# A change to a kernel

A Trainium2 kernel in raw Bass. Each change is traced through the code before it is run; then its result is given, and at the end why.

## The inputs

From the reference program:

~~~python
D_MODEL = 2048
BATCH = 1
SEQ = 512
DEPTH = 1
Q_BLOCK = 128
HEAD_WIDTH = 128
MLA_HEADS = (D_MODEL // 2) // HEAD_WIDTH
MLA_NOPE_DIM = 128
MLA_ROPE_DIM = 64
MLA_V_DIM = 128
MLA_QK_DIM = MLA_NOPE_DIM + MLA_ROPE_DIM
MLA_Q_RANK = 768
MLA_KV_RANK = 512
MLA_WIDTH = MLA_HEADS * MLA_V_DIM
FOX_HEADS = (D_MODEL // 2) // HEAD_WIDTH
FOX_HEAD_DIM = HEAD_WIDTH
FOX_WIDTH = FOX_HEADS * FOX_HEAD_DIM
D_MIX = MLA_WIDTH + FOX_WIDTH
ROPE_THETA = 10000.0
NORM_EPS = 1e-6
IN_SPLITS = (MLA_Q_RANK, MLA_KV_RANK, MLA_ROPE_DIM, MLA_WIDTH,
             FOX_WIDTH, FOX_WIDTH, FOX_WIDTH, FOX_HEADS, FOX_WIDTH)
D_IN = (MLA_Q_RANK + MLA_KV_RANK + MLA_ROPE_DIM + MLA_WIDTH
        + 4 * FOX_WIDTH + FOX_HEADS)
D_MIX_2 = D_MODEL
RMS_EPS = 1e-6
NEG_INF = -1e30
TINY = 1e-30
WIDTH_A = D_MIX_2 // 2
HEAD_DIM_A = 128
N_HEADS_A = WIDTH_A // HEAD_DIM_A
N_KV_A = 2
GROUP_A = N_HEADS_A // N_KV_A
KV_A = N_KV_A * HEAD_DIM_A
CMP_BLOCK = 32
CMP_STRIDE = 16
CMP_HIDDEN = 256
def setup_inputs(seed=0):
    out = dict(first_inputs(seed))
    for name, value in second_inputs(seed + 1).items():
        if name != "x":
            out[name + "_2"] = value
    return out
def setup_inputs(seed=0):
    import zlib
    import numpy as np
    out = dict(_drawn_inputs(seed))
    spreads = {}
    factors = {'g_q_latent': 8.0,
     'g_kv_latent': 7.053,
     'g_post': 4.019,
     'cmp_k_w1_2': 3.95,
     'cmp_k_w2_2': 3.97,
     'cmp_k_pos_2': 8.0,
     'cmp_v_pos_2': 6.965,
     'sinks_2': 27.795,
     'norm_g_2': 8.0,
     'final_g_2': 32.801}
    for name, (base, spread) in spreads.items():
        noise = np.random.default_rng([zlib.crc32(name.encode()), seed]).standard_normal(out[name].shape)
        drawn = base * np.exp(spread * noise) if base else spread * noise
        out[name] = __import__('jax').numpy.asarray(drawn.astype(out[name].dtype))
    for name, factor in factors.items():
        out[name] = (out[name] * factor).astype(out[name].dtype)
    return out
~~~

## The kernel

This version passes the check below. Parts that the changes do not touch are left out, as marked.

~~~python
import math
from contextlib import ExitStack
import concourse.bass as bass
from concourse import mybir
import numpy as np
F32 = mybir.dt.float32
F32R = mybir.dt.float32r
BF16 = mybir.dt.bfloat16
I32 = mybir.dt.int32
ALU = mybir.AluOpType
ACT = mybir.ActivationFunctionType
AX = mybir.AxisListType
S = 512
P = 128
NQ = S // P
D = 2048
KT = D // P
QR_T, KV_T = 6, 4
NHEAD = 8
NPAIR = 8
NCMP, JB = 31, 32
EPS = 1e-6
NEG = -1e30
SLOTS = 4
LEAD = 2
U_MISC = 0
U_FOX = 2
U_GATE = U_FOX + 8 * NHEAD
U_LAT = U_GATE + 16
U_MLA = U_LAT + 20
U_OUT1 = U_MLA + 32
U_CMPIN = U_OUT1 + 32
U_KV = U_CMPIN + 8
U_GA = U_KV + 16
# ... lines 35 to 37 left out
U_A = U_W2 + 3
U_KVB = U_A + 4 * (NHEAD - 1)
U_B = U_KVB + 4
U_OUT2 = U_B + 4 * NPAIR
U_END = U_OUT2 + 32
N_MISC = 0
N_FOX = 1
N_GATE = N_FOX + 4 * NHEAD
N_LAT = N_GATE + 8
N_MLA = N_LAT + 10
N_OUT1 = N_MLA + 28
N_CMPIN = N_OUT1 + 16
N_KV = N_CMPIN + 4
N_GA = N_KV + 8
N_A = N_GA + 1
N_KVB = N_A + 16
N_B = N_KVB + 2
N_OUT2 = N_B + 16
A_FOX, A_MLA, A_A = 0, 8, 16
ROW = [0, 128, 384, 768]
COL = [0, 512, 896, 1152]
CAUSAL = 1280
WROW = [0, 128, 384, 640]
WCOL = [0, 256, 512, 768]
BANDED = 896
EARLY = [0, 1, 2, 3, 4, 5, 8, 9, 6, 12, 13, 14, 15, 10, 11, 7]
NATURAL = list(range(KT))
X_PARTS = [0, 2, 4, 8, 12, KT]
POOL_TILES = 6
MLA_TILES = [6, 4, 4, 3, 3, 6, 4, 4]
FIRST_BANK = {2: 0, 3: 1, 4: 2}
SC_FOX, SC_MLA, SC_A, SC_B = 128 ** -0.5, 192 ** -0.5, 128 ** -0.5, 64 ** -0.5
class At:
    def __init__(self, base, lap=0, per=0):
        self.base, self.lap, self.per = base, lap, per
    def __call__(self, more=0):
        return self.base + more + self.lap * self.per if self.per else self.base + more
    def on(self, more):
        return At(self.base + more, self.lap, self.per)
    def slot(self):
        assert self.per % SLOTS == 0
        return self.base % SLOTS
    def round(self):
        r = self.base // SLOTS
        return r + self.lap * (self.per // SLOTS) if self.per else r
def build(nc, t):
    ctx = ExitStack()
    with ctx:
        _build(nc, t, ctx)
def _build(nc, d, ctx):
# ... lines 88 to 90 left out
    def place(name, shape, dtype=F32, offset=None):
        size = int(np.prod(shape[1:])) * (2 if dtype == BF16 else 4)
        if offset is None:
            offset = at["next"]
            at["next"] = offset + -(-size // 32) * 32
        at[name] = offset
        assert offset + size <= base + arena, (name, offset + size - base - arena)
        return nc.alloc_sbuf_tensor_at(name, shape, dtype, offset=offset)
# ... lines 99 to 104 left out
    rb = place("rb", [P, S])
    y = place("y", [P, S])
    yv = place("yv", [P, S])
    e_t = place("e_t", [P, S])
    gate = place("gate", [P, S])
# ... lines 110 to 112 left out
    ident = place("ident", [P, P])
    ones = place("ones", [P, P])
# ... lines 115 to 119 left out
    nm = place("nm", [P, 16])
    nms = place("nms", [P, 16])
    lsum = place("lsum", [P, 16])
    rinv = place("rinv", [P, 16])
    nsink = place("nsink", [P, 16])
    stage = at["next"]
    acc = place("acc", [P, S], offset=at["prob"])
# ... lines 127 to 129 left out
    def pair(name, shape, offset=None):
        size = 4 * int(np.prod(shape[1:]))
        if offset is None:
            offset = at["next"]
            at["next"] = offset + 2 * size
        return (place(name + "_h", shape, F32R, offset), place(name + "_l", shape, F32R, offset + size))
# ... lines 136 to 172 left out
    def group_kv(g, where):
        return {n: pair(f"{n}{g}", [P, S] if n[0] == "k" else [P, NQ, P], where + 4096 * i)
                for i, n in enumerate(("ks", "kw", "vs", "vw"))}
# ... lines 176 to 191 left out
    xr2 = [place("xr20", [P, S], offset=kv0), place("xr21", [P, S], offset=kv0 + 2048)]
# ... lines 193 to 198 left out
    def c(name, j=0, w=1):
        return cvec[:, cv[name][0] + j:cv[name][0] + j + w]
    def bank(name):
        return ctx.enter_context(nc.psum_tensor(name, [P, S], F32))
    sb = [bank(f"scores{i}") for i in range(4)]
    pj = [bank(f"strip{i}") for i in range(2)]
    po, px = bank("outputs"), bank("odds")
    def sem(name):
        return ctx.enter_context(nc.semaphore(name))
    raw_full = [sem(f"raw_full{s}") for s in range(SLOTS)]
    w_hi, w_lo, w_used = sem("w_hi"), sem("w_lo"), sem("w_used")
# ... lines 210 to 212 left out
    acc_ready, sum_done, ms_done, rs_done, rb_done = (sem("acc_ready"), sem("sum_done"), sem("ms_done"),
                                                      sem("rs_done"), sem("rb_done"))
    y_done, ev_act, r_done = sem("y_done"), sem("ev_act"), sem("r_done")
# ... lines 216 to 220 left out
                                                          sem("ptc_done"), sem("ptc_hi"), sem("ptc_lo"))
    red, tab, lfs, lft, cumd, selc = sem("red"), sem("tab"), sem("lfs"), sem("lft"), sem("cumd"), sem("selc")
    krd, lat_act, cumh = sem("krd"), sem("lat_act"), sem("cumh")
    xn_in, xn_done, xn_out, x_back = sem("xn_in"), sem("xn_done"), sem("xn_out"), sem("x_back")
    xn_in2 = sem("xn_in2")
    gad, hact, hdve, hpe, fin, stored = sem("gad"), sem("hact"), sem("hdve"), sem("hpe"), sem("fin"), sem("stored")
    blk_made, blk_hi, blk_lo, hid_turned = sem("blk_made"), sem("blk_hi"), sem("blk_lo"), sem("hid_turned")
    prescaled, fin_pool = sem("prescaled"), sem("fin_pool")
    scaled = sem("scaled")
    block = ctx.enter_context(nc.Block())
    @block.sync
    def _(sp):
        sp.dma_start(cvec[:, :n], d["cvec"]).then_inc(cvec_in, 16)
        def x_part(i):
            tiles = slice(X_PARTS[i], X_PARTS[i + 1])
            sp.dma_start(o[:, tiles, :], d["xt"][:, tiles, :]).then_inc(x_in[i], 16)
        def first_unit(u):
            sp.dma_start(raw[u][:, :], d["w"][u, :, :]).then_inc(raw_full[u], 16)
        first_unit(0)
        x_part(0)
        first_unit(1)
        x_part(1)
        x_part(2)
        first_unit(2)
        x_part(3)
        first_unit(3)
        x_part(4)
        for dst, name in ((ident, "ident"), (ones, "ones"), (identb, "identb"), (maskd, "maskd"), (maskw, "maskw"),
                          (maskc, "maskc")):
            sp.dma_start(dst[:, :], d[name]).then_inc(consts_in, 16)
        with sp.Fori(1, U_END // SLOTS) as r:
            for s in range(SLOTS):
                sp.wait_ge(w_lo, r * SLOTS + (s + 1 - SLOTS))
                sp.dma_start(raw[s][:, :], d["w"][bass.ds(r * SLOTS + s, 1), :, :].rearrange("a p n -> p (a n)"))\
                  .then_inc(raw_full[s], 16)
        for u in range(U_END // SLOTS * SLOTS, U_END):
            sp.wait_ge(w_lo, u + 1 - SLOTS)
            sp.dma_start(raw[u % SLOTS][:, :], d["w"][u, :, :]).then_inc(raw_full[u % SLOTS], 16)
        by_dve = by_pool = 0
        for i in range(KT):
            if i % 8 in (1, 4, 7):
                by_pool += 1
                sp.wait_ge(fin_pool, by_pool)
                j = by_pool - 1
            else:
                by_dve += 1
                sp.wait_ge(fin, by_dve)
                j = POOL_TILES + by_dve - 1
            sp.dma_start(d["out"][:, j, :], o[:, j, :]).then_inc(stored, 16)
        sp.wait_ge(stored, 16 * KT)
    @block.gpsimd
    def _(g):
        g.dma_start(posi[:, :], d["pos"]).then_inc(pos_in, 16)
        g.memset(acc[:, :], 0.0)
        for j in range(KT):
            g.drain()
            g.wait_ge(sq_done, j + 1)
            g.tensor_tensor(acc[:, :], acc[:, :], sq[j % 2][:, :], ALU.add).then_inc(sq_used, 1)
        g.drain()
        g.nop().then_inc(acc_ready, 1)
        g.wait_ge(x_lo, KT)
        g.dma_start(sel[:, :, :], d["sel"]).then_inc(tri_in, 16)
        g.dma_start(trif[:, :], d["tri"]).then_inc(tri_in, 16)
        g.wait_ge(o_done, 16)
        for j, w in ((0, 4), (4, 4), (8, 4), (12, 2)):
            g.dma_start(x_again[0][:, j:j + w, :], d["xt"][:, j:j + w, :]).then_inc(x_back, 16)
        g.dma_start(x_again[1][:, :, :], d["xt"][:, 14:16, :]).then_inc(x_back, 16)
        g.wait_ge(x_back, 16 * 5)
        for j in range(KT):
            g.wait_ge(scaled, j + 1)
            g.tensor_tensor(o[:, j, :], o[:, j, :], again[j][0][:, again[j][1], :], ALU.add).then_inc(xn_done, 1)
            if j % 4 == 3:
                g.wait_ge(xn_done, j + 1)
                g.dma_start(d["xn"][:, j - 3:j + 1, :], o[:, j - 3:j + 1, :]).then_inc(xn_out, 16)
        g.dma_start(cos2[:, :], d["cos_a"]).then_inc(tab2_in, 16)
        g.dma_start(sin2[:, :], d["sin_a"]).then_inc(tab2_in, 16)
        g.wait_ge(r_done, N_KVB)
        g.dma_start(cos2[:, :], d["cos_b"]).then_inc(tab2_in, 16)
        g.dma_start(sin2[:, :], d["sin_b"]).then_inc(tab2_in, 16)
        g.wait_ge(o_done, 32)
        for j in range(2):
            g.dma_start(xr2[j][:, :], d["xn"][:, j, :]).then_inc(xn_in if j == 0 else xn_in2, 16)
        with g.Fori(0, KT // 2 - 1) as i:
            for j in range(2):
                g.wait_ge(y_done, N_OUT2 + 1 + j + i * 2)
                g.dma_start(xr2[j][:, :], d["xn"][:, bass.ds(2 * i + 2 + j, 1), :].rearrange("p a n -> p (a n)"))\
                 .then_inc(xn_in if j == 0 else xn_in2, 16)
        g.wait_ge(prescaled, POOL_TILES)
        g.wait_ge(rb_done, 6)
        for j in range(POOL_TILES):
            g.tensor_tensor(o[:, j, :], o[:, j, :], rb[:, :], ALU.mult).then_inc(fin_pool, 1)
    def three(pe, out, ah, al, bh, bl, first, last, shared=False):
        pe.matmul(out, ah, bh, start=first, stop=False, skip_group_check=shared)
        pe.matmul(out, ah, bl, start=False, stop=False, skip_group_check=shared)
        return pe.matmul(out, al, bh, start=False, stop=last, skip_group_check=shared)
    def unit(pe, u, tiles, out, first, last, operand=(xh, xl), ready=None, free=None):
        s = u.slot()
        pe.wait_ge(w_lo, u(1))
        if free is not None:
            pe.wait_ge(y_done, free)
        for i, (a, b) in enumerate(tiles):
            if ready is not None:
                pe.wait_ge(ready[0], ready[1] + b + 1)
            cols = slice(128 * a, 128 * a + 128)
            ins = three(pe, out, wh[s][:, cols], wl[s][:, cols], operand[0][:, b, :], operand[1][:, b, :],
                        first and i == 0, last and i == len(tiles) - 1)
        ins.then_inc(w_used, 1)
    def half(pe, u, n_at, h, free, ready=None, into=None):
        unit(pe, u, [(i, 8 * h + i) for i in range(8)], (into or pj[n_at % 2])[:, :], h == 0, h == 1,
             ready=ready, free=free if h == 0 else None)
    def scores(pe, a, terms, last_a=None):
        for t in range(NQ):
            keys = slice(0, P * (t + 1))
            mine = slice(P * t, P * t + P)
            out = sb[t][:, keys]
            for qq, kk in terms:
                three(pe, out, qq[0][:, mine], qq[1][:, mine], kk[0][:, keys], kk[1][:, keys], True, False)
            yield t, out, mine, keys
    def causal(pe, t, a):
        pe.matmul(sb[t][:, P * t:P * t + P], identb[:, :], maskd[:, :], start=False, stop=True).then_inc(s_done, 1)
    def pe_scores(pe, a, terms, forget=False, stacked=None, masks=NQ):
        for t, out, mine, keys in scores(pe, a, terms):
            if stacked is not None:
                pe.matmul(out, stacked[:, mine], kr[0][:, keys], start=False, stop=False)
                pe.matmul(out, stacked[:, mine], kr[1][:, keys], start=False, stop=False)
            if forget:
                pe.matmul(out, selr[:, :], cum[:, keys], start=False, stop=False)
            if t % masks == masks - 1:
                for done in range(t + 1 - masks, t + 1):
                    causal(pe, done, a)
    def pe_turn(pe, a):
        pe.wait_ge(p_norm, a + 1)
        for t in range(NQ):
            for w in range(t, NQ):
                ins = pe.transpose(sb[t][:, P * (w - t):P * (w - t) + P], prob[:, ROW[w] + P * t:ROW[w] + P * t + P],
                                   ident[:, :])
            ins.then_inc(pt_done, 1)
    def pe_out(pe, a, vv, first=True, last=True, outs_done=None):
        if first and outs_done is not None:
            pe.wait_ge(o_done, outs_done)
        for t in range(NQ):
            pe.wait_ge(pt_lo, 4 * a + t + 1)
            cols = slice(COL[t], COL[t] + S - P * t)
            ins = three(pe, po[:, P * t:S], vv[0][:, t, :], vv[1][:, t, :], pth[:, cols], ptl[:, cols],
                        first and t == 0, last and t == NQ - 1)
        if last:
            ins.then_inc(pv_done, 1)
    def pe_turn_v(pe, strip, into=px):
        pe.wait_ge(y_done, strip)
        pe.wait_ge(r_done, strip - 1)
        for t in range(NQ):
            ins = pe.transpose(into[:, P * t:P * t + P], yv[:, P * t:P * t + P], ident[:, :])
        ins.then_inc(vt_done, 1)
    def pe_together(pe, u, n_at, steps, count, order=NATURAL, strips=(0, 1), squares=None):
        for j in steps:
            pe.wait_ge(x_lo, count + j + 1)
            for s in strips:
                at_ = At(u + 2 * (j // 8) + s)
                if j % 8 == 0:
                    pe.wait_ge(w_lo, at_(1))
                if j == 0 and n_at + s >= 2:
                    pe.wait_ge(y_done, n_at + s - 1)
                cols = slice(P * (j % 8), P * (j % 8) + P)
                ins = three(pe, pj[(n_at + s) % 2][:, :], wh[at_.slot()][:, cols], wl[at_.slot()][:, cols],
                            xh[:, order[j], :], xl[:, order[j], :], j == 0, j == KT - 1)
                if j % 8 == 7:
                    ins.then_inc(w_used, 1)
            if squares is not None:
                pe.wait_ge(sq_done, squares + j + 1)
                pe.matmul(px[:, :], ones[:, :], sq[j % 2][:, :], start=j == 0, stop=j == KT - 1).then_inc(sq_used, 1)
    def pe_sum(pe, i):
        pe.wait_ge(acc_ready, i + 1)
        pe.matmul(px[:, :], ones[:, :], acc[:, :], start=True, stop=True).then_inc(sum_done, 1)
    @block.tensor
    def _(pe):
        pe_together(pe, U_MISC, N_MISC, range(KT), 0)
        pe.wait_ge(consts_in, 16 * 6)
        pe_sum(pe, 0)
        half(pe, At(U_FOX + 2), N_FOX + 1, 0, None, into=sb[0])
        half(pe, At(U_FOX + 3), N_FOX + 1, 1, None, into=sb[0])
        half(pe, At(U_FOX + 4), N_FOX + 2, 0, None, into=sb[1])
        pe.wait_ge(lfs, 1)
        for t in range(NQ):
# ... lines 404 to 414 left out
        half(pe, At(U_FOX + 7), N_FOX + 3, 1, None)
        def fox(h, u, n_, last):
            for s in range(8):
                if s == 0:
                    pe.wait_ge(r_done, n_(-1))
                    pe.wait_ge(selc, h + 1)
                    pe_scores(pe, h, [(q, k)], forget=True)
# ... lines 422 to 454 left out
        def pe_mla_scores(a, qq, kk, part):
            pe_scores(pe, a, [(qq, kk)], stacked=qr[part])
        def mla(p, u, n_, steps):
# ... lines 458 to 471 left out
            pe_out(pe, a, va, outs_done=a)
            pe.wait_ge(r_done, n_(-1))
            pe_mla_scores(a + 1, qb, kb, 1)
            if not steps:
# ... lines 476 to 484 left out
            else:
                pe_together(pe, U_OUT1, N_OUT1, range(8, 13), 2 * KT - 6, EARLY)
                pe.wait_ge(r_done, n_(0))
            pe_out(pe, a + 1, vb, outs_done=a + 1)
        n0 = At(N_MLA)
        for s in range(8):
            if s == 1:
                pe.wait_ge(ms_done, 2)
                pe_sum(pe, 2)
            if s == 5:
                pe_turn_v(pe, n0(3))
            mla_unit(s, At(U_MLA), n0, True)
        with pe.Fori(0, 3) as p:
            mla(p, At(U_MLA + 8, p, 8), At(N_MLA + 7, p, 7), True)
        mla(3, At(U_OUT1), At(N_OUT1), False)
        pe_together(pe, U_OUT1, N_OUT1, range(13, KT), 2 * KT - 6, EARLY)
        with pe.Fori(0, KT // 2 - 1) as i:
            for s in range(4):
                half(pe, At(U_OUT1 + 4 + s, i, 4), N_OUT1 + s // 2, s % 2, N_OUT1 + 1 + s // 2 + i * 2)
        pe_sum(pe, 3)
        pe_together(pe, U_CMPIN, N_CMPIN, range(KT), 3 * KT - 6, squares=KT)
        for s in range(4, 8):
            half(pe, At(U_CMPIN + s), N_CMPIN + s // 2, s % 2, None, into=sb[s // 2 - 2])
        with pe.Fori(0, 2) as i:
            for s in range(4):
                half(pe, At(U_KV + s, i, 4), N_KV + s // 2, s % 2, N_KV - 1 + s // 2 + i * 2)
        for s in range(8):
            half(pe, At(U_KV + 8 + s), N_KV + 4 + s // 2, s % 2, N_KV + 3 + s // 2)
            if s in (2, 4, 6):
# ... lines 514 to 518 left out
        def turn_hidden(which):
            pe.wait_ge(gad, which + 1)
            for m in range(2):
                ins = pe.transpose(sb[2 + which][:, 64 * m:64 * m + 64], hid[:, P * m:P * m + P], ident[0:64, 0:64])
            ins.then_inc(hid_turned, 1)
        for which in range(2):
            pe.wait_ge(blk_lo, 2 * which + 2)
            for i in range(8):
                u = At(U_W1 + 8 * which + i)
                pe.wait_ge(w_lo, u(1))
                for a in range(4):
                    j = 4 * i + a
                    cols = slice(256 * a, 256 * a + 256)
                    ins = three(pe, sb[which][0:64, 0:256], blkp[which][0][:, j, :], blkp[which][1][:, j, :],
                                wh[u.slot()][:, cols], wl[u.slot()][:, cols], j == 0, j == JB - 1)
                ins.then_inc(w_used, 1)
                if which and i == 1:
                    turn_hidden(0)
# ... lines 537 to 541 left out
        pe.wait_ge(w_lo, u(1))
        pe.wait_ge(r_done, N_A)
        for which in range(2):
            for m in range(2):
# ... lines 546 to 614 left out
        def b_pair(p, u, n_, steps):
            a = 2 * NHEAD + 16
            pe.wait_ge(r_done, n_(-1))
            b_scores(p)
            if steps:
# ... lines 620 to 644 left out
                                pth[:, cols], ptl[:, cols], hh == 0 and t == 0, hh == 1 and t == NQ - 1, True)
            ins.then_inc(pv_done, 1)
        with pe.Fori(0, NPAIR - 1) as p:
            b_pair(p, At(U_B + 4, p, 4), At(N_B + 2, p, 2), True)
        b_pair(NPAIR - 1, At(U_OUT2), At(N_OUT2), False)
        pe_together(pe, U_OUT2, N_OUT2, range(15, KT), 4 * KT - 6)
        with pe.Fori(0, KT // 2 - 1) as i:
            for s in range(4):
                half(pe, At(U_OUT2 + 4 + s, i, 4), N_OUT2 + s // 2, s % 2, N_OUT2 + 1 + s // 2 + i * 2)
        pe_sum(pe, 4)
    def act_hi(a, u, cols=1024):
        s = u.slot()
        a.wait_ge(raw_full[s], (u.round() + 1) * 16)
        if u.per or u.base >= SLOTS:
            a.wait_ge(w_used, u(1 - SLOTS))
        a.activation(wh[s][:, :cols], raw[s][:, :cols], ACT.Copy).then_inc(w_hi, 1)
    def act_part(a, n_, dst, src):
        a.wait_ge(y_done, n_ + 1)
        a.activation(dst, src, ACT.Copy).then_inc(ev_act, 1)
    def act_part_v(a, turned, dst, src=px):
        a.wait_ge(vt_done, turned)
        a.activation(dst, src[:, :].rearrange("p (t d) -> p t d", t=NQ), ACT.Copy).then_inc(ev_act, 1)
    def act_gate(a, n_, src):
        a.wait_ge(y_done, n_ + 1)
        a.activation(e_t[:, :], src, ACT.Tanh, scale=0.5).then_inc(ev_act, 1)
    def act_exps(a, i, scale):
        a.wait_ge(nm_done, i + 1)
        for t in range(NQ):
            w = P * (t + 1)
            a.activation(prob[:, ROW[t]:ROW[t] + w], sb[t][:, 0:w], ACT.Exp, bias=nms[:, t:t + 1], scale=scale,
                         accum_out=lsum[:, t:t + 1]).then_inc(p_exp, 1)
    def act_turned(a, i):
        for t in range(NQ):
            a.wait_ge(pt_done, 4 * i + t + 1)
            w = S - P * t
            a.activation(pth[:, COL[t]:COL[t] + w], sb[t][:, 0:w], ACT.Copy).then_inc(pt_hi, 1)
    def act_rms(a, i):
        a.wait_ge(ms_done, i + 1)
        a.activation(nrt[:, :], nrm[:, :], ACT.Ln)
        a.drain()
        a.activation(nrt[:, :], nrt[:, :], ACT.Exp, scale=-0.5).then_inc(rs_done, 1)
    @block.scalar
    def _(a):
        a.wait_ge(cvec_in, 16)
        a.activation(nms[:, 0:1], c("invf"), ACT.Copy)
        act_hi(a, At(0))
        act_hi(a, At(1))
        for j in range(KT):
            if j in X_PARTS:
                a.wait_ge(x_in[X_PARTS.index(j)], 16)
            a.activation(xh[:, j, :], o[:, j, :], ACT.Copy, scale=c("g_pre", j)).then_inc(x_hi, 1)
            if j >= 2:
                a.wait_ge(sq_used, j - 1)
# ... lines 698 to 704 left out
        act_rms(a, 0)
        a.wait_ge(y_done, 1)
        a.activation(kr[0][0:64, :], y[0:64, :], ACT.Copy)
        a.activation(kr[0][64:128, :], y[0:64, :], ACT.Copy).then_inc(ev_act, 1)
        act_hi(a, At(7))
        act_part(a, N_FOX, q[0][:, :], y[:, :])
# ... lines 711 to 718 left out
        a.wait_ge(cumd, 1)
        a.activation(cum[0:64, :], px[0:64, :], ACT.Copy, scale=1.0 / SC_FOX).then_inc(cumh, 1)
        act_hi(a, At(9))
        a.wait_ge(krd, 1)
        def act_sel(i, reg):
            a.activation(selr[:, :], sel[:, reg, :].rearrange("p a n -> p (a n)") if not isinstance(reg, int)
                         else sel[:, reg, :], ACT.Copy).then_inc(selc, 1)
        act_sel(0, 0)
        act_hi(a, At(10))
# ... lines 728 to 758 left out
        def two_strips(u, evac):
            act_hi(a, u.on(2))
            act_hi(a, u.on(3))
            evac(0)
            act_hi(a, u.on(4))
            act_hi(a, u.on(5))
            evac(1)
        with a.Fori(0, 2) as i:
            two_strips(At(U_GATE + 8, i, 4), lambda j: act_gate(a, N_GATE + 4 + j + i * 2, y[:, :]))
        def lat_square(n_, src):
            a.wait_ge(y_done, n_ + 1)
            a.activation(e_t[:, :], src, ACT.Square).then_inc(ev_act, 1)
        def lat_hi(tiles):
            for j in tiles:
                g_ = c("g_q", j) if j < QR_T else c("g_kv", j - QR_T)
                a.activation(xh[:, j, :], lat[:, j, :], ACT.Copy, scale=g_).then_inc(x_hi, 1)
# ... lines 775 to 788 left out
        def mla_evacs(n_, k_):
            if k_ in (2, 6):
                return
            if k_ == 3:
                a.wait_ge(y_done, n_(3) + 1)
                a.activation(qr[0][0:64, :], y[0:64, :], ACT.Copy)
                a.activation(qr[1][64:128, :], y[64:128, :], ACT.Copy).then_inc(ev_act, 1)
                return
            dst = {0: qa, 1: ka, 4: qb, 5: kb}[k_]
            act_part(a, n_(k_), dst[0][:, :], (yv if k_ == 4 else y)[:, :])
        def mla_hi(u, s):
            m = (s + LEAD) % 8
            act_hi(a, u.on(s + LEAD), 1024 if m < 2 else 128 * MLA_TILES[m])
# ... lines 802 to 815 left out
        def out_hi(tiles):
            for j in tiles:
                a.activation(xh[:, j, :], o[:, j, :], ACT.Copy).then_inc(x_hi, 1)
# ... lines 819 to 857 left out
        mla(3, At(U_OUT1), At(N_OUT1), False)
        out_hi(EARLY[13:15])
        a.wait_ge(o_done, 16)
        out_hi(EARLY[15:])
        def out_square(n_, src):
            a.wait_ge(y_done, n_ + 1)
            a.activation(e_t[:, :], src, ACT.Square).then_inc(ev_act, 1)
        for j in range(2):
            act_hi(a, At(U_OUT1 + 4 + j))
        for j in range(2):
            out_square(N_OUT1 + j, o[:, j, :])
        with a.Fori(0, KT // 2 - 1) as i:
            two_strips(At(U_OUT1 + 4, i, 4), lambda j: out_square(
                N_OUT1 + 2 + j + i * 2, o[:, bass.ds(2 * i + 2 + j, 1), :].rearrange("p a n -> p (a n)")))
        act_hi(a, At(U_CMPIN + 2))
        act_hi(a, At(U_CMPIN + 3))
        act_rms(a, 3)
        for j in range(KT):
            a.wait_ge(xn_done, j + 1)
            a.activation(xh[:, j, :], o[:, j, :], ACT.Copy, scale=c("g_2", j)).then_inc(x_hi, 1)
            if j >= 2:
                a.wait_ge(sq_used, KT + j - 1)
            a.activation(sq[j % 2][:, :], o[:, j, :], ACT.Square).then_inc(sq_done, 1)
            if j in (11, 13):
                act_hi(a, At(U_CMPIN + (j - 3) // 2))
        act_hi(a, At(U_CMPIN + 6))
# ... lines 884 to 887 left out
        def kv_loop(base, nbase, first_turn):
            for g_ in range(2):
                def evac(j):
                    n_ = nbase + 2 * g_ + j
                    if first_turn is None:
                        blocks_hi(2 * g_ + j)
                        act_part(a, n_, kvg[g_][("ks", "kw")[j]][0][:, :], y[:, :])
                    else:
                        act_part_v(a, first_turn + 2 * g_ + j, kvg[g_][("vs", "vw")[j]][0][:, :, :])
                two_strips(At(base + 4 * g_), evac)
        def blocks_hi(i):
            a.wait_ge(blk_made, i + 1)
            a.activation(blkp[i // 2][0][:, 16 * (i % 2):16 * (i % 2) + 16, :], blk[:, :, :], ACT.Copy).then_inc(blk_hi, 1)
        kv_loop(U_KV, N_KV, None)
        kv_loop(U_KV + 8, N_KV + 4, 17)
# ... lines 903 to 905 left out
        a.activation(gat[:, :, :], px[:, :].rearrange("p (t d) -> p t d", t=NQ)[:, :, 0:24], ACT.Tanh,
                     scale=0.5).then_inc(ev_act, 1)
        def hidden_hi(which):
            a.wait_ge(hid_turned, which + 1)
            a.activation(hidp[0][:, which, :, :], sb[2 + which][:, 0:P].rearrange("p (m c) -> p m c", m=2), ACT.Copy,
                         scale=0.5).then_inc(hact, 1)
# ... lines 912 to 1008 left out
        for j in range(2):
            out_square(N_OUT2 + j, o[:, j, :])
        with a.Fori(0, KT // 2 - 2) as i:
            two_strips(At(U_OUT2 + 4, i, 4), lambda j: out_square(
                N_OUT2 + 2 + j + i * 2, o[:, bass.ds(2 * i + 2 + j, 1), :].rearrange("p a n -> p (a n)")))
        for j in range(POOL_TILES):
            a.activation(o[:, j, :], o[:, j, :], ACT.Copy, scale=c("g_fin", j)).then_inc(prescaled, 1)
        act_hi(a, At(U_END - 2))
        act_hi(a, At(U_END - 1))
        for j in range(2):
            out_square(N_OUT2 + 14 + j, o[:, 14 + j, :])
        act_rms(a, 5)
    def lo(v_, u, cols=1024):
        s = u.slot()
        v_.wait_ge(w_hi, u(1))
        v_.tensor_tensor(wl[s][:, :cols], raw[s][:, :cols], wh[s][:, :cols].bitcast(F32), ALU.subtract)\
          .then_inc(w_lo, 1)
    def take(v_, n_, bank_, used, times, dst):
        v_.drain()
        v_.wait_ge(w_used, used)
        src = pj[bank_] if isinstance(bank_, int) else bank_
        v_.tensor_tensor(dst, src[:, :], times[:, :], ALU.mult).then_inc(y_done, 1)
    def take_rope(v_, bank_, used, cos_, sin_, half_, dst, rows=P, bump=True):
        v_.drain()
        v_.wait_ge(w_used, used)
        src = pj[bank_] if isinstance(bank_, int) else bank_
        for p0 in range(0, rows, 2 * half_):
            a_, b_ = slice(p0, p0 + half_), slice(p0 + half_, p0 + 2 * half_)
            v_.tensor_tensor(e_t[a_, :], src[b_, :], sin_[a_, :], ALU.mult)
            v_.tensor_tensor(e_t[b_, :], src[a_, :], sin_[b_, :], ALU.mult)
        v_.tensor_tensor(dst, src[0:rows, :], cos_[0:rows, :], ALU.mult)
        v_.drain()
        v_.tensor_tensor(dst, dst, e_t[0:rows, :], ALU.add).then_inc(y_done, 1)
    def rest(v_, n_, dst, src, hi):
        v_.drain()
        v_.wait_ge(ev_act, n_ + 1)
        v_.tensor_tensor(dst, src, hi.bitcast(F32), ALU.subtract).then_inc(r_done, 1)
    def rest_y(v_, n_, pr):
        rest(v_, n_, pr[1][:, :], y[:, :], pr[0][:, :])
    def rest_v(v_, n_, pr, src=px):
        rest(v_, n_, pr[1][:, :, :], src[:, :].rearrange("p (t d) -> p t d", t=NQ), pr[0][:, :, :])
    def silu(v_, n_, dst):
        v_.drain()
        v_.wait_ge(ev_act, n_ + 1)
        v_.scalar_tensor_tensor(dst, e_t[:, :], 1.0, y[:, :], ALU.add, ALU.mult).then_inc(r_done, 1)
    def maxima(v_, i, scale):
        v_.drain()
        for t in range(NQ):
            v_.wait_ge(s_done, 4 * i + t + 1)
            v_.tensor_reduce(nm[:, t:t + 1], sb[t][:, 0:P * (t + 1)], AX.X, ALU.max, negate=True)
        v_.drain()
        v_.tensor_scalar(nms[:, 0:4], nm[:, 0:4], scale, None, ALU.mult).then_inc(nm_done, 1)
    def divide(v_, i, times=None):
        v_.drain()
        v_.wait_ge(p_exp, 4 * i + 4)
        v_.reciprocal(rinv[:, 0:4], lsum[:, 0:4])
        v_.drain()
        if times is not None:
            v_.tensor_tensor(rinv[:, 0:4], rinv[:, 0:4], times, ALU.mult)
            v_.drain()
        for t in range(NQ):
            cols = slice(ROW[t], ROW[t] + P * (t + 1))
            ins = v_.tensor_scalar(prob[:, cols], prob[:, cols], rinv[:, t:t + 1], None, ALU.mult)
        ins.then_inc(p_norm, 1)
    def turned(v_, i):
        for t in range(NQ):
            v_.wait_ge(pt_hi, 4 * i + t + 1)
            w = S - P * t
            cols = slice(COL[t], COL[t] + w)
            v_.tensor_tensor(ptl[:, cols], sb[t][:, 0:w], pth[:, cols].bitcast(F32), ALU.subtract)\
              .then_inc(pt_lo, 1)
    def head_out(v_, i, dst, by):
        v_.drain()
        v_.wait_ge(pv_done, i + 1)
        v_.scalar_tensor_tensor(dst, po[:, :], 0.5, by, ALU.mult, ALU.mult).then_inc(o_done, 1)
    def o_at(reg):
        if isinstance(reg, int):
            return o[:, reg, :]
        return o[:, bass.ds(reg, 1), :].rearrange("p a n -> p (a n)")
    def rms_ms(v_, i, width):
        v_.drain()
        if i == 4:
            v_.wait_ge(sq_used, 2 * KT)
        else:
            v_.wait_ge(sum_done, i + 1 if i < 4 else 5)
        v_.tensor_scalar(nrm[:, :], px[:, :], 1.0 / width, EPS, ALU.mult, ALU.add).then_inc(ms_done, 1)
    def rms_rb(v_, i, dst):
        v_.drain()
        v_.wait_ge(rs_done, i + 1)
        v_.tensor_tensor(e_t[:, :], nrt[:, :], nrt[:, :], ALU.mult)
        v_.drain()
        v_.scalar_tensor_tensor(e_t[:, :], e_t[:, :], -0.5, nrm[:, :], ALU.mult, ALU.mult)
        v_.drain()
        v_.scalar_tensor_tensor(dst[:, :], e_t[:, :], 1.5, nrt[:, :], ALU.add, ALU.mult).then_inc(rb_done, 1)
        v_.drain()
    @block.vector
    def _(v_):
        v_.wait_ge(cvec_in, 16)
        v_.wait_ge(pos_in, 16)
        def angles():
            v_.tensor_copy(ang[0][:, :], posi[:, :])
            v_.drain()
            v_.tensor_scalar(ang[0][:, :], ang[0][:, :], c("invf"), None, ALU.mult)
            v_.drain()
            v_.tensor_scalar(ang[1][:, :], ang[0][:, :], 1.0 / (2 * math.pi), 12582912.0, ALU.mult, ALU.add)
            v_.drain()
            v_.tensor_scalar(ang[1][:, :], ang[1][:, :], -12582912.0, None, ALU.add)
        def reduce_angles():
            c1 = 6.28125
            c2 = float(np.float32(np.round((2 * math.pi - c1) * 2 ** 20) / 2 ** 20))
            c3 = 2 * math.pi - c1 - c2
            for part in (c1, c2, c3):
                v_.drain()
                v_.scalar_tensor_tensor(ang[0][:, :], ang[1][:, :], -part, ang[0][:, :], ALU.mult, ALU.add)
        def both_angles():
            pi = 3.1415925
            v_.drain()
            v_.tensor_scalar(ang[2][:, :], ang[0][:, :], math.pi / 2, None, ALU.add)
            v_.drain()
            v_.tensor_scalar(ang[1][:, :], ang[2][:, :], math.pi, -2 * math.pi, ALU.is_gt, ALU.mult)
            v_.tensor_scalar(ang[0][:, :], ang[0][:, :], pi, -pi, ALU.min, ALU.max)
            v_.drain()
            v_.tensor_tensor(ang[2][:, :], ang[2][:, :], ang[1][:, :], ALU.add)
            v_.drain()
            v_.tensor_scalar(ang[2][:, :], ang[2][:, :], pi, -pi, ALU.min, ALU.max).then_inc(tab, 1)
# ... lines 1134 to 1136 left out
        def x_rest(j, src, g_, count):
            v_.wait_ge(x_hi, count + j + 1)
            if g_ is None:
                v_.tensor_tensor(xl[:, j, :], src, xh[:, j, :].bitcast(F32), ALU.subtract).then_inc(x_lo, 1)
            else:
                v_.scalar_tensor_tensor(xl[:, j, :], src, g_, xh[:, j, :].bitcast(F32), ALU.mult, ALU.subtract)\
                  .then_inc(x_lo, 1)
# ... lines 1144 to 1234 left out
        def two_strips(u, evac):
            lo(v_, u.on(2))
            lo(v_, u.on(3))
            evac(0, u(2))
            lo(v_, u.on(4))
            lo(v_, u.on(5))
            evac(1, u(4))
        with v_.Fori(0, 2) as i:
            def evac(j, used):
                take(v_, None, (N_GATE + j) % 2, used, rb, y[:, :])
                silu(v_, N_GATE + 4 + j + i * 2, o_at(4 + j + i * 2))
# ... lines 1246 to 1248 left out
        def lat_evac(n_, into):
            v_.drain()
            v_.wait_ge(ev_act, n_ + 1)
            v_.tensor_tensor(into[:, :], into[:, :], e_t[:, :], ALU.add).then_inc(r_done, 1)
        for first, laps, into in ((0, 3, acc), (3, 1, sq[0])):
            with v_.Fori(first, first + laps) as i:
                def evac(j, used):
                    take(v_, None, (N_LAT + j) % 2, used, rb,
                         lat[:, bass.ds(i * 2 + j, 1), :].rearrange("p a n -> p (a n)"))
                    lat_evac(N_LAT + j + i * 2, into)
                two_strips(At(U_LAT, i, 4), evac)
        v_.drain().then_inc(acc_ready, 1)
        def lat_lo(tiles):
            for j in tiles:
                x_rest(j, lat[:, j, :], c("g_q", j) if j < QR_T else c("g_kv", j - QR_T), KT)
# ... lines 1264 to 1276 left out
        def mla_lo(u, s):
            m = (s + LEAD) % 8
            lo(v_, u.on(s + LEAD), 1024 if m < 2 else 128 * MLA_TILES[m])
        def mla_take(k_, used, first=False):
            from_ = sb[FIRST_BANK[k_]] if first and k_ in FIRST_BANK else k_ % 2
            if k_ == 3:
                take_rope(v_, from_, used, cosq, sinq, 32, y[:, :])
            else:
                take(v_, None, from_, used, rq if k_ in (0, 4) else rkv,
                     yv[:, :] if k_ in (2, 4, 6) else y[:, :])
        dst = {0: qa, 1: ka, 4: qb, 5: kb}
        def rest_of(n_, k_):
            if k_ == 3:
                v_.drain()
                v_.wait_ge(ev_act, n_(3) + 1)
                v_.tensor_tensor(qr[0][64:128, :], y[0:64, :], qr[0][0:64, :].bitcast(F32), ALU.subtract)
                v_.tensor_tensor(qr[1][0:64, :], y[64:128, :], qr[1][64:128, :].bitcast(F32), ALU.subtract)\
                  .then_inc(r_done, 1)
                return
            rest(v_, n_(k_), dst[k_][1][:, :], (yv if k_ == 4 else y)[:, :], dst[k_][0][:, :])
# ... lines 1297 to 1314 left out
        def out_lo(steps_):
            for j in steps_:
                v_.wait_ge(x_hi, 2 * KT - 6 + j + 1)
                v_.tensor_tensor(xl[:, EARLY[j], :], o[:, EARLY[j], :], xh[:, EARLY[j], :].bitcast(F32), ALU.subtract)\
                  .then_inc(x_lo, 1)
# ... lines 1320 to 1367 left out
        with v_.Fori(0, 3) as p:
            mla(p, At(U_MLA + 8, p, 8), At(N_MLA + 7, p, 7), True)
        mla(3, At(U_OUT1), At(N_OUT1), False)
        out_lo(range(13, KT))
        v_.memset(acc[:, :], 0.0)
        def add_square(n_):
            v_.drain()
            v_.wait_ge(ev_act, n_)
            v_.tensor_tensor(acc[:, :], acc[:, :], e_t[:, :], ALU.add).then_inc(r_done, 1)
        def out1(first, i):
            def evac(j, used):
                v_.drain()
                v_.wait_ge(w_used, used)
                v_.tensor_copy(o_at(first + j + i * 2), pj[(N_OUT1 + j) % 2][:, :]).then_inc(y_done, 1)
                add_square(N_OUT1 + 1 + first + j + i * 2)
            return evac
        for j in range(2):
            lo(v_, At(U_OUT1 + 4 + j))
        for j in range(2):
            out1(0, 0)(j, U_OUT1 + 3 + j)
        with v_.Fori(0, KT // 2 - 1) as i:
            two_strips(At(U_OUT1 + 4, i, 4), out1(2, i))
        v_.drain().then_inc(acc_ready, 1)
        lo(v_, At(U_CMPIN + 2))
        rms_ms(v_, 3, D)
        lo(v_, At(U_CMPIN + 3))
        rms_rb(v_, 3, rb)
        def scale_tile(j):
            v_.scalar_tensor_tensor(o[:, j, :], o[:, j, :], c("g_post", j), rb[:, :], ALU.mult, ALU.mult)\
              .then_inc(scaled, 1)
        for j in range(3):
            scale_tile(j)
        for j in range(KT):
            if j + 3 < KT:
                scale_tile(j + 3)
            x_rest(j, o[:, j, :], c("g_2", j), 3 * KT - 6)
            if j in (12, 14):
                lo(v_, At(U_CMPIN + j // 2 - 2))
# ... lines 1406 to 1412 left out
        def take_cmp(j, used):
            b = (N_CMPIN + j) % 2 if j < 2 else sb[j - 2]
            if j < 2:
                take_rope(v_, b, used, cos2, sin2, 64, cmp_in[0][:, j, :])
            else:
                take(v_, None, b, used, rb, cmp_in[1][:, j - 2, :])
            v_.drain().then_inc(r_done, 1)
        take_cmp(0, U_CMPIN + 3)
        take_cmp(1, U_CMPIN + 4)
# ... lines 1422 to 1427 left out
        def blocks(i):
            pos = c("pos_v" if i // 2 else "pos_k", 0, 32)
            jh = i % 2
            v_.drain()
            for g_ in range(2):
                src = cmp_in[i // 2][:, g_, :].rearrange("p (c j) -> p c j", j=16)
                ins = v_.tensor_tensor(blk[:, :, 32 * g_:32 * g_ + NCMP],
                                       src[:, jh:jh + NCMP, :].rearrange("p c j -> p j c"),
                                       pos[:, 16 * jh:16 * jh + 16].unsqueeze(2).to_broadcast([P, 16, NCMP]), ALU.add)
            ins.then_inc(blk_made, 1)
        def blocks_lo(i):
            v_.drain()
            v_.wait_ge(blk_hi, i + 1)
            half_ = slice(16 * (i % 2), 16 * (i % 2) + 16)
            v_.tensor_tensor(blkp[i // 2][1][:, half_, :], blk[:, :, :], blkp[i // 2][0][:, half_, :].bitcast(F32),
                             ALU.subtract).then_inc(blk_lo, 1)
        for g_ in range(2):
            def evac(j, used):
                blocks(2 * g_ + j)
                take_rope(v_, (N_KV + j) % 2, used, cos2, sin2, 64, y[:, :])
                blocks_lo(2 * g_ + j)
                rest_y(v_, N_KV + 2 * g_ + j - 4, kvg[g_][("ks", "kw")[j]])
            two_strips(At(U_KV + 4 * g_), evac)
        for g_ in range(2):
            def evac(j, used):
                take(v_, None, (N_KV + j) % 2, used, rb, yv[:, :])
                rest_v(v_, N_KV + 4 + 2 * g_ + j - 4, kvg[g_][("vs", "vw")[j]])
# ... lines 1455 to 1460 left out
        def hidden_lo(which):
            v_.drain()
            v_.wait_ge(hact, 2 * which + 2)
            v_.scalar_tensor_tensor(hidp[1][:, which, :, :], sb[2 + which][:, 0:P].rearrange("p (m c) -> p m c", m=2),
                                    0.5, hidp[0][:, which, :, :].bitcast(F32), ALU.mult, ALU.subtract).then_inc(hdve, 1)
# ... lines 1466 to 1492 left out
            def gate_of(branch):
                return gat[:, :, bass.ds(h * 3 + branch, 1)].rearrange("p t a -> p (t a)")
# ... lines 1495 to 1615 left out
        v_.memset(acc[:, :], 0.0)
        def out2(first, i):
            def evac(j, used):
                v_.drain()
                v_.wait_ge(xn_in if j == 0 else xn_in2, 16 * (first // 2 + 1) + i * 16)
                v_.wait_ge(w_used, used)
                v_.tensor_tensor(o_at(first + j + i * 2), pj[(N_OUT2 + j) % 2][:, :], xr2[j][:, :], ALU.add)\
                  .then_inc(y_done, 1)
                add_square(N_OUT2 + 1 - 4 + first + j + i * 2)
            return evac
        for j in range(2):
            lo(v_, At(U_OUT2 + 4 + j))
        for j in range(2):
            out2(0, 0)(j, U_OUT2 + 3 + j)
        with v_.Fori(0, KT // 2 - 2) as i:
            two_strips(At(U_OUT2 + 4, i, 4), out2(2, i))
        lo(v_, At(U_END - 2))
        lo(v_, At(U_END - 1))
        out2(14, 0)(0, U_END - 2)
        out2(14, 0)(1, U_END)
        v_.drain().then_inc(acc_ready, 1)
        rms_ms(v_, 5, D)
        rms_rb(v_, 5, rb)
        for j in range(POOL_TILES, KT):
            v_.scalar_tensor_tensor(o[:, j, :], o[:, j, :], c("g_fin", j), rb[:, :], ALU.mult, ALU.mult)\
              .then_inc(fin, 1)
def kernel(**inputs):
    import concourse.bacc as bacc
    from concourse.bass_utils import run_bass_kernel_spmd
    a = {k_: np.asarray(v_) for k_, v_ in inputs.items()}
    f = np.float32
    def cols(g):
        return np.ascontiguousarray(g.reshape(-1, P).T)
    units = []
    def put(tiles):
        u = np.zeros((P, 1024), f)
        for i, tile in enumerate(tiles):
            u[:, P * i:P * i + tile.shape[1]] = tile
        units.append(u)
    def strip(w, order, per=8):
        kt = w.shape[0] // P
        for k0 in range(0, kt, per):
            put([w[P * i:P * i + P][:, order] for i in range(k0, min(k0 + per, kt))])
# ... lines 1659 to 1709 left out
    both = [np.concatenate([64 * p + r(64), 64 * (p + 8) + r(64)]) for p in range(NPAIR)]
# ... lines 1711 to 1727 left out
    bf = np.broadcast_to(np.tile(a["b_forget"][0], NQ), (P, 4 * NHEAD))
# ... lines 1729 to 1754 left out
    d = {k_: nc.dram_tensor(f"in_{k_}", v_.shape, mybir.dt.from_np(v_.dtype), kind="ExternalInput").ap()
         for k_, v_ in arrays.items()}
    d["xn"] = nc.dram_tensor("xn", (P, KT, S), F32, kind="Internal").ap()
    d["out"] = nc.dram_tensor("out", (P, KT, S), F32, kind="ExternalOutput").ap()
# ... lines 1759 to 1763 left out
~~~

## The check

Each version is built for the chip and then run in the instruction-level simulator with its race detector on. The run must end, and the outputs must be finite and agree with the reference within bounds. A version can fail by a data race, a semaphore race, a deadlock, NaN or inf, wrong values, a read of memory that it has not written, or a refusal by the build. The simulator fills memory that was never written with NaN and refuses most reads of bytes that still belong to an earlier tile.

## Change 1, to the kernel above

~~~diff
--- before.py
+++ after.py
@@ -63,7 +63,8 @@
 EARLY = [0, 1, 2, 3, 4, 5, 8, 9, 6, 12, 13, 14, 15, 10, 11, 7]
 NATURAL = list(range(KT))
 X_PARTS = [0, 2, 4, 8, 12, KT]
-POOL_TILES = 6
+POOL_TILES = 5
+POOL_AT = (2, 5, 8, 11, 14)
 MLA_TILES = [6, 4, 4, 3, 3, 6, 4, 4]
 FIRST_BANK = {2: 0, 3: 1, 4: 2}
 SC_FOX, SC_MLA, SC_A, SC_B = 128 ** -0.5, 192 ** -0.5, 128 ** -0.5, 64 ** -0.5
@@ -227,6 +228,7 @@
     blk_made, blk_hi, blk_lo, hid_turned = sem("blk_made"), sem("blk_hi"), sem("blk_lo"), sem("hid_turned")
     prescaled, fin_pool = sem("prescaled"), sem("fin_pool")
     scaled = sem("scaled")
+    diag_done, spread = sem("diag_done"), sem("spread")
     block = ctx.enter_context(nc.Block())
     @block.sync
     def _(sp):
@@ -258,7 +260,7 @@
             sp.dma_start(raw[u % SLOTS][:, :], d["w"][u, :, :]).then_inc(raw_full[u % SLOTS], 16)
         by_dve = by_pool = 0
         for i in range(KT):
-            if i % 8 in (1, 4, 7):
+            if i in POOL_AT:
                 by_pool += 1
                 sp.wait_ge(fin_pool, by_pool)
                 j = by_pool - 1
@@ -306,7 +308,7 @@
                 g.dma_start(xr2[j][:, :], d["xn"][:, bass.ds(2 * i + 2 + j, 1), :].rearrange("p a n -> p (a n)"))\
                  .then_inc(xn_in if j == 0 else xn_in2, 16)
         g.wait_ge(prescaled, POOL_TILES)
-        g.wait_ge(rb_done, 6)
+        g.wait_ge(rb_done, 5)
         for j in range(POOL_TILES):
             g.tensor_tensor(o[:, j, :], o[:, j, :], rb[:, :], ALU.mult).then_inc(fin_pool, 1)
     def three(pe, out, ah, al, bh, bl, first, last, shared=False):
@@ -391,6 +393,23 @@
     def pe_sum(pe, i):
         pe.wait_ge(acc_ready, i + 1)
         pe.matmul(px[:, :], ones[:, :], acc[:, :], start=True, stop=True).then_inc(sum_done, 1)
+    def pe_token_sums(pe, i, squared):
+        pe.wait_ge(acc_ready, i + 1)
+        for t in range(NQ):
+            pe.matmul(px[:, t:t + 1], acc[:, P * t:P * t + P], ones[:, 0:1], start=t == 0, stop=False,
+                      skip_group_check=True)
+        pe.wait_ge(ev_act, squared)
+        for t in range(NQ):
+            ins = pe.matmul(px[:, t:t + 1], e_t[:, P * t:P * t + P], ones[:, 0:1], start=False, stop=t == NQ - 1,
+                            skip_group_check=True)
+        ins.then_inc(sum_done, 1)
+    def pe_spread(pe, k_, banks):
+        for out in banks:
+            for t in range(NQ):
+                pe.wait_ge(diag_done, NQ * k_ + t + 1)
+                ins = pe.matmul(out[:, P * t:P * t + P], ones[:, :], gate[:, P * t:P * t + P], start=t == 0,
+                                stop=t == NQ - 1, skip_group_check=True)
+            ins.then_inc(spread, 1)
     @block.tensor
     def _(pe):
         pe_together(pe, U_MISC, N_MISC, range(KT), 0)
@@ -501,7 +520,8 @@
         with pe.Fori(0, KT // 2 - 1) as i:
             for s in range(4):
                 half(pe, At(U_OUT1 + 4 + s, i, 4), N_OUT1 + s // 2, s % 2, N_OUT1 + 1 + s // 2 + i * 2)
-        pe_sum(pe, 3)
+        pe_token_sums(pe, 3, N_OUT1 + KT)
+        pe_spread(pe, 0, (po,))
         pe_together(pe, U_CMPIN, N_CMPIN, range(KT), 3 * KT - 6, squares=KT)
         for s in range(4, 8):
             half(pe, At(U_CMPIN + s), N_CMPIN + s // 2, s % 2, None, into=sb[s // 2 - 2])
@@ -651,7 +671,8 @@
         with pe.Fori(0, KT // 2 - 1) as i:
             for s in range(4):
                 half(pe, At(U_OUT2 + 4 + s, i, 4), N_OUT2 + s // 2, s % 2, N_OUT2 + 1 + s // 2 + i * 2)
-        pe_sum(pe, 4)
+        pe_token_sums(pe, 4, N_OUT2 + KT - 4)
+        pe_spread(pe, 1, (po, sb[0]))
     def act_hi(a, u, cols=1024):
         s = u.slot()
         a.wait_ge(raw_full[s], (u.round() + 1) * 16)
@@ -683,6 +704,9 @@
         a.activation(nrt[:, :], nrm[:, :], ACT.Ln)
         a.drain()
         a.activation(nrt[:, :], nrt[:, :], ACT.Exp, scale=-0.5).then_inc(rs_done, 1)
+    def act_root(a, i):
+        a.wait_ge(ms_done, i + 1)
+        a.activation(nms[:, 0:4], nm[:, 0:4], ACT.Sqrt).then_inc(rs_done, 1)
     @block.scalar
     def _(a):
         a.wait_ge(cvec_in, 16)
@@ -864,6 +888,7 @@
             a.activation(e_t[:, :], src, ACT.Square).then_inc(ev_act, 1)
         for j in range(2):
             act_hi(a, At(U_OUT1 + 4 + j))
+        a.activation(nms[:, 8:9], c("invf"), ACT.Sqrt)
         for j in range(2):
             out_square(N_OUT1 + j, o[:, j, :])
         with a.Fori(0, KT // 2 - 1) as i:
@@ -871,7 +896,7 @@
                 N_OUT1 + 2 + j + i * 2, o[:, bass.ds(2 * i + 2 + j, 1), :].rearrange("p a n -> p (a n)")))
         act_hi(a, At(U_CMPIN + 2))
         act_hi(a, At(U_CMPIN + 3))
-        act_rms(a, 3)
+        act_root(a, 3)
         for j in range(KT):
             a.wait_ge(xn_done, j + 1)
             a.activation(xh[:, j, :], o[:, j, :], ACT.Copy, scale=c("g_2", j)).then_inc(x_hi, 1)
@@ -1015,9 +1040,12 @@
             a.activation(o[:, j, :], o[:, j, :], ACT.Copy, scale=c("g_fin", j)).then_inc(prescaled, 1)
         act_hi(a, At(U_END - 2))
         act_hi(a, At(U_END - 1))
+        a.activation(nms[:, 8:9], c("invf"), ACT.Sqrt)
         for j in range(2):
             out_square(N_OUT2 + 14 + j, o[:, 14 + j, :])
-        act_rms(a, 5)
+        act_root(a, 5)
+        a.wait_ge(spread, 3)
+        a.activation(rb[:, :], sb[0][:, :], ACT.Copy).then_inc(rb_done, 1)
     def lo(v_, u, cols=1024):
         s = u.slot()
         v_.wait_ge(w_hi, u(1))
@@ -1101,6 +1129,21 @@
         v_.drain()
         v_.scalar_tensor_tensor(dst[:, :], e_t[:, :], 1.5, nrt[:, :], ALU.add, ALU.mult).then_inc(rb_done, 1)
         v_.drain()
+    def token_rms(v_, i):
+        v_.wait_ge(sum_done, i + 1 if i < 4 else 5)
+        v_.tensor_scalar(nm[:, 0:4], px[:, 0:4], 1.0 / D, EPS, ALU.mult, ALU.add).then_inc(ms_done, 1)
+        v_.wait_ge(rs_done, i + 1)
+        v_.reciprocal(rinv[:, 0:4], nms[:, 0:4])
+        v_.drain()
+        v_.tensor_tensor(rinv[:, 4:8], rinv[:, 0:4], rinv[:, 0:4], ALU.mult)
+        v_.drain()
+        v_.scalar_tensor_tensor(rinv[:, 4:8], rinv[:, 4:8], -0.5, nm[:, 0:4], ALU.mult, ALU.mult)
+        v_.drain()
+        v_.scalar_tensor_tensor(rinv[:, 4:8], rinv[:, 4:8], 1.5, rinv[:, 0:4], ALU.add, ALU.mult)
+        v_.drain()
+        for t in range(NQ):
+            v_.tensor_scalar(gate[:, P * t:P * t + P], ident[:, :], rinv[:, 4 + t:5 + t], None, ALU.mult)\
+              .then_inc(diag_done, 1)
     @block.vector
     def _(v_):
         v_.wait_ge(cvec_in, 16)
@@ -1374,26 +1417,31 @@
             v_.drain()
             v_.wait_ge(ev_act, n_)
             v_.tensor_tensor(acc[:, :], acc[:, :], e_t[:, :], ALU.add).then_inc(r_done, 1)
-        def out1(first, i):
+        def out1(first, i, last=False):
             def evac(j, used):
                 v_.drain()
                 v_.wait_ge(w_used, used)
                 v_.tensor_copy(o_at(first + j + i * 2), pj[(N_OUT1 + j) % 2][:, :]).then_inc(y_done, 1)
-                add_square(N_OUT1 + 1 + first + j + i * 2)
+                if last and j == 1:
+                    v_.drain().then_inc(r_done, 1)
+                else:
+                    add_square(N_OUT1 + 1 + first + j + i * 2)
+                if last and j == 0:
+                    v_.drain().then_inc(acc_ready, 1)
             return evac
         for j in range(2):
             lo(v_, At(U_OUT1 + 4 + j))
         for j in range(2):
             out1(0, 0)(j, U_OUT1 + 3 + j)
-        with v_.Fori(0, KT // 2 - 1) as i:
+        with v_.Fori(0, KT // 2 - 2) as i:
             two_strips(At(U_OUT1 + 4, i, 4), out1(2, i))
-        v_.drain().then_inc(acc_ready, 1)
+        two_strips(At(U_CMPIN - 4), out1(14, 0, True))
+        token_rms(v_, 3)
         lo(v_, At(U_CMPIN + 2))
-        rms_ms(v_, 3, D)
         lo(v_, At(U_CMPIN + 3))
-        rms_rb(v_, 3, rb)
+        v_.wait_ge(spread, 1)
         def scale_tile(j):
-            v_.scalar_tensor_tensor(o[:, j, :], o[:, j, :], c("g_post", j), rb[:, :], ALU.mult, ALU.mult)\
+            v_.scalar_tensor_tensor(o[:, j, :], o[:, j, :], c("g_post", j), po[:, :], ALU.mult, ALU.mult)\
               .then_inc(scaled, 1)
         for j in range(3):
             scale_tile(j)
@@ -1632,12 +1680,14 @@
         lo(v_, At(U_END - 2))
         lo(v_, At(U_END - 1))
         out2(14, 0)(0, U_END - 2)
-        out2(14, 0)(1, U_END)
         v_.drain().then_inc(acc_ready, 1)
-        rms_ms(v_, 5, D)
-        rms_rb(v_, 5, rb)
+        v_.wait_ge(xn_in2, 16 * 8)
+        v_.wait_ge(w_used, U_END)
+        v_.tensor_tensor(o[:, 15, :], pj[(N_OUT2 + 1) % 2][:, :], xr2[1][:, :], ALU.add).then_inc(y_done, 1)
+        token_rms(v_, 5)
+        v_.wait_ge(spread, 2)
         for j in range(POOL_TILES, KT):
-            v_.scalar_tensor_tensor(o[:, j, :], o[:, j, :], c("g_fin", j), rb[:, :], ALU.mult, ALU.mult)\
+            v_.scalar_tensor_tensor(o[:, j, :], o[:, j, :], c("g_fin", j), po[:, :], ALU.mult, ALU.mult)\
               .then_inc(fin, 1)
 def kernel(**inputs):
     import concourse.bacc as bacc
~~~

### Trace

1. The hunks, in order.
 - `POOL_TILES` goes from 6 to 5, and `POOL_AT` sets the store order in SP.
 - Semaphores `diag_done` and `spread` are added.
 - The Pool wait on `rb_done` goes from 6 to 5.
 - `pe_token_sums` is added (px columns 0..3, from acc and e_t), as is `pe_spread` (ones times gate, into po and at the end sb[0]). They replace `pe_sum(pe, 3)` and `pe_sum(pe, 4)`.
 - ACT gets `act_root` (nm to nms), two dummy Sqrt writes to `nms[:, 8:9]`, and a final copy sb[0] to rb.
 - DVE gets `token_rms` (nm, rinv, gate). `out1` gets a `last` form and its loop loses a lap. scale_tile and the final multiply read po. `out2(14, 0)(1, U_END)` is opened out without its square add.

2. The algebra. `pe.matmul(px[:, t:t + 1], acc[:, P * t:P * t + P], ones[:, 0:1], ...)` computes lhsT.T @ rhs. Row m of column t is the sum over partitions of acc for token 128t+m. The second four matmuls add the same sum of e_t. `token_rms` forms m = sum/D + EPS, r = 1/sqrt(m), then ((r²·-0.5)·m + 1.5)·r, a Newton step. `gate[p, 128t+c] = ident[p, c]·rinv[p, 4+t]`, and `ones.T @ gate` gives rinv of token 128t+c on every partition. That equals the old rb.

3. Do the start flags keep the columns apart? In px only t=0 of the first pass has start. The Trainium skill's PSUM page states that this clears the written bits of the whole 2 KiB bank on the quadrants written. All 128 partitions are written, so columns 1..3 then overwrite and the e_t pass adds. In po, `start=t == 0` clears the bank, and blocks 1..3 overwrite once each. No second start falls inside either group. Each output is within one bank, and all operands are F32 in SBUF.

4. Are the square sums complete? The DVE loop is now `Fori(0, KT // 2 - 2)`: lap 0 takes tiles 2, 3 and lap 5 takes 12, 13. Then `two_strips(At(U_CMPIN - 4), out1(14, 0, True))` runs. U_OUT1 = 2+64+16+20+32 = 134 and U_CMPIN = 166, so the base is 162; the old lap 6 was 138+24 = 162, slot 2 both ways. Tile 14 waits w_used 164 and tile 15 waits 166, as before. Tile 14 still does add_square, then `v_.drain().then_inc(acc_ready, 1)`. Tile 15's square stays in e_t. acc therefore holds 15 tiles and e_t the sixteenth.

5. Is the ev_act threshold right? The old last add_square waited `N_OUT1 + 1 + 14 + 1` = N_OUT1+16, and PE waits `N_OUT1 + KT`, the same value. At the end the old wait was N_OUT2+1-4+14+1 = N_OUT2+12, and PE waits `N_OUT2 + KT - 4`, also the same. The thresholds agree.

6. Can ACT overwrite e_t while tile 14's add reads it? ACT's square 15 waits y_done of copy 15. In out1 that copy follows the drains after add_square; in the opened tail, `v_.drain().then_inc(acc_ready, 1)` stands before the tensor_tensor. After PE reads e_t, the next DVE write to it comes after the `sum_done` wait, so those matmuls are complete. Closed.

7. Counts of the other semaphores. out1's tile 15 keeps its r_done through `v_.drain().then_inc(r_done, 1)`, so later r_done thresholds do not shift. Out2's last r_done is gone, but nothing printed after it waits there. ms_done still gets its fourth and sixth increments in token_rms, and rs_done likewise in act_root. sum_done gets 4 and 5, matching `i + 1 if i < 4 else 5`. acc_ready's fourth and fifth come earlier in DVE order, and PE reaches them after its last half.

8. rb_done: calls 3 and 5 of rms_rb go and one ACT increment comes. If the old total was the six that Pool awaited, the new one is five. The fifth comes from ACT after `spread` 3, hence after DVE's diag_done and all of DVE's earlier increments. Pool's `wait_ge(rb_done, 5)` therefore implies the copy into rb is done. DVE's last reads of rb precede diag_done, so that ACT write is ordered too.

9. Does anything cycle at the first boundary? DVE stops in token_rms before `lo(U_CMPIN + 2)`. ACT meanwhile needs raw and w_used for U_CMPIN+2 and +3. The loads need w_lo up to 166, that is, units through 165, already made. w_used 166 comes from the last OUT1 half. PE reaches token_sums without any CMPIN weight. ACT then reaches act_root, DVE receives rs_done, makes four diagonals, and PE spreads. The chain ends.

10. The second boundary: PE waits acc_ready 5 and the last square. The tail waits `xn_in2, 16 * 8`; Pool issues 1+7 loads on it, so 128 is reached. w_used U_END comes from the last half. spread reaches 2 after po and 3 after sb[0], and DVE and ACT wait for those. Diag waits are 1..4, then 5..8. All are met.

11. Is po free, and does it last? Before spread, head_out reads of po precede diag_done in DVE with drains between. Afterwards, scale_tile reads po up to tile 15. PE's next po write can come only after pe_together has seen x_lo for every tile. x_rest(15) waits x_hi, which needs xn_done, which needs `scaled` 16. Every read of po is complete by then. At the end nothing rewrites po.

12. sb[0] and px at the end. The turned scores in sb[0] were read by ACT and DVE before DVE reached this tail. ACT's reads are joined through pt_hi, which DVE awaits. PE writes sb[0] while DVE may read po, a different bank. px is read by DVE while PE waits for diag_done. The later CMPIN squares restart px only after sq_done, downstream of scaled. No bank is shared by two engines at once.

13. Small tiles. token_rms's nm write is followed by ms_done for ACT, and nms is read after rs_done. Each rinv dependency has a drain between, including before the scalar operand of the gate writes. The dummy nms column 8 is written by ACT from cvec, awaited at its start. mla uses nms columns 0:4. Uses of other columns in a_head and b_pair are left out, but both dummies lie outside those phases, and later DVE writes follow ACT's ev_act.

14. Who orders ident for DVE, which waits on no constants in the printed lines? PE waits `consts_in` 96 before pe_sum 0, and sum_done carries that to DVE. gate is allocated F32 [P, S] with its own offset, and each of its four blocks is written by its diagonal before PE reads that block. The second writing follows PE's first reads by many waits. Uses of gate in the fox heads are left out, and no verdict rests on them.

15. Operands and stores. DVE's new multiplies have one PSUM tensor input, po. Pool touches only o and rb in SBUF. ACT's sb[0] read is fp32. `POOL_AT` gives five Pool stores and eleven DVE stores, j = 5..15, against fin's eleven increments. ACT prescales tiles 0..4 and Pool multiplies the same five.

16. Weighing. No failing step was found. The riskiest new access is PE's direct read of e_t as the sixteenth square, closed by `pe.wait_ge(ev_act, squared)` and the later sum_done wait. Next is po held across scale_tile, closed by x_lo. The forecast is a pass. The remaining doubt is in left-out users of gate, rb_done and the small columns.

Verdict before the run: it passes the check (chance of passing: 83 in 100).

### Result

The version passed the check. It also gave the right result on a Trainium2 chip.

## Why change 1 passed

A near version failed with a data race:

~~~text
PsumBankConflict: PSUM bank conflict (core 0): Activation READ(outputs) and the earlier DVE READ(outputs) both use PSUM bank 6, partitions 0-31, and nothing orders them: the earlier instruction is DVE instruction #1683 and engine Activation is only synchronized with DVE instructions through #1672.
[cut]
~~~

From that version to this one:

~~~diff
--- before.py
+++ after.py
@@ -309,5 +309,5 @@
                  .then_inc(xn_in if j == 0 else xn_in2, 16)
         g.wait_ge(prescaled, POOL_TILES)
-        g.wait_ge(rb_done, 6)
+        g.wait_ge(rb_done, 5)
         for j in range(POOL_TILES):
             g.tensor_tensor(o[:, j, :], o[:, j, :], rb[:, :], ALU.mult).then_inc(fin_pool, 1)
@@ -404,10 +404,11 @@
                             skip_group_check=True)
         ins.then_inc(sum_done, 1)
-    def pe_spread(pe, k_):
-        for t in range(NQ):
-            pe.wait_ge(diag_done, NQ * k_ + t + 1)
-            ins = pe.matmul(po[:, P * t:P * t + P], ones[:, :], gate[:, P * t:P * t + P], start=t == 0, stop=t == NQ - 1,
-                            skip_group_check=True)
-        ins.then_inc(spread, 1)
+    def pe_spread(pe, k_, banks):
+        for out in banks:
+            for t in range(NQ):
+                pe.wait_ge(diag_done, NQ * k_ + t + 1)
+                ins = pe.matmul(out[:, P * t:P * t + P], ones[:, :], gate[:, P * t:P * t + P], start=t == 0,
+                                stop=t == NQ - 1, skip_group_check=True)
+            ins.then_inc(spread, 1)
     @block.tensor
     def _(pe):
@@ -521,5 +522,5 @@
                 half(pe, At(U_OUT1 + 4 + s, i, 4), N_OUT1 + s // 2, s % 2, N_OUT1 + 1 + s // 2 + i * 2)
         pe_token_sums(pe, 3, N_OUT1 + KT)
-        pe_spread(pe, 0)
+        pe_spread(pe, 0, (po,))
         pe_together(pe, U_CMPIN, N_CMPIN, range(KT), 3 * KT - 6, squares=KT)
         for s in range(4, 8):
@@ -672,5 +673,5 @@
                 half(pe, At(U_OUT2 + 4 + s, i, 4), N_OUT2 + s // 2, s % 2, N_OUT2 + 1 + s // 2 + i * 2)
         pe_token_sums(pe, 4, N_OUT2 + KT - 4)
-        pe_spread(pe, 1)
+        pe_spread(pe, 1, (po, sb[0]))
     def act_hi(a, u, cols=1024):
         s = u.slot()
@@ -1044,6 +1045,6 @@
             out_square(N_OUT2 + 14 + j, o[:, 14 + j, :])
         act_root(a, 5)
-        a.wait_ge(spread, 2)
-        a.activation(rb[:, :], po[:, :], ACT.Copy).then_inc(rb_done, 1)
+        a.wait_ge(spread, 3)
+        a.activation(rb[:, :], sb[0][:, :], ACT.Copy).then_inc(rb_done, 1)
     def lo(v_, u, cols=1024):
         s = u.slot()
~~~

The place most easily broken is the last broadcast of the reciprocal root. Two engines need it at once: DVE multiplies tiles 5 to 15 straight from `po[:, :]` after `v_.wait_ge(spread, 2)`, and ACT copies it to `rb` for Pool, which cannot read PSUM. Nothing orders ACT's copy with those DVE reads, nor needs to, so long as the banks differ.

The near version had ACT run `a.activation(rb[:, :], po[:, :], ACT.Copy)` after `spread` 2, the count DVE also waits on. Its message names that pair: Activation READ(outputs) and DVE READ(outputs), PSUM bank 6, partitions 0-31. Both are reads. The deciding rule is in the message and on the Trainium skill's PSUM page: two engines may not access one bank and quadrant at once, reads against reads included.

Here `pe_spread(pe, 1, (po, sb[0]))` makes the broadcast twice, and ACT waits `a.wait_ge(spread, 3)` and reads `sb[0][:, :]`. PE's second write goes to `sb[0]` while DVE reads `po`, so that overlap is also on different banks. At the first boundary only DVE reads the broadcast from `po`, so one copy suffices.

Pool's wait becomes `g.wait_ge(rb_done, 5)`: two `rms_rb` calls go and one ACT increment comes. The near version's 6 was not what the message reported.

The trace in hindsight. The forecast was right. Step 12 decided it: "PE writes sb[0] while DVE may read po, a different bank", and "No bank is shared by two engines at once". Step 16, however, ranked the direct read of `e_t` and the lifetime of `po` above this place; the near run shows the ACT and DVE reads of the broadcast were the tighter spot. Step 8 took the old total of six from Pool's wait, since some `rms_rb` calls are left out; the pass settles that five is reached. Steps 13 and 14 left users of the small columns and of `gate` open in unseen lines; the simulator met no fault there, and the chip result was right.

To carry over. When a change lets two engines take one broadcast straight from PSUM, check that each reads its own bank or is ordered with the other, because two reads of one bank and quadrant also conflict.
